# A change to a kernel

A Trainium2 kernel in raw Bass. Each change is traced through the code before it is run; then its result is given, and at the end why.

## The inputs

From the reference program:

~~~python
D_MODEL = 1024
BATCH = 1
SEQ = 256
DEPTH = 2
MIX_WIDTH = D_MODEL
CONV_CH = MIX_WIDTH // 2
CONV_GROUPS = 8
CONV_K = 31
DIFF_WIDTH = MIX_WIDTH - CONV_CH
HEAD_DIM = 64
N_DIFF_HEADS = DIFF_WIDTH // (2 * HEAD_DIM)
D_FF = 2816
NUM_BUCKETS = 32
MAX_DISTANCE = 128
BLOCK_Q = 128
EPS = 1e-6
IN_COLS = 2 * CONV_CH + 3 * DIFF_WIDTH
CHUNK = 64
N_MIXERS = 2
N_A_LAYERS = (DEPTH + 1) // 2
N_B_LAYERS = DEPTH // 2
RET_HEADS = 4
RET_QK_DIM = D_MODEL // RET_HEADS
RET_V_DIM = 2 * RET_QK_DIM
RET_V_WIDTH = RET_HEADS * RET_V_DIM
RET_IN_WIDTH = 2 * D_MODEL + 2 * RET_V_WIDTH
ROPE_BASE = 10000.0
SGU_BLOCK = 128
SGU_GROUPS = 8
SGU_FFN = 6 * D_MODEL
SGU_HALF = SGU_FFN // 2
SGU_GROUP_DIM = SGU_HALF // SGU_GROUPS
PEER_HEADS = 8
PEER_NKEYS = 128
PEER_EXPERTS = PEER_NKEYS * PEER_NKEYS
PEER_KEY_DIM = 256
PEER_HALF = PEER_KEY_DIM // 2
PEER_TOPK = 16
PEER_TOKEN_BLOCK = 128
_drawn_inputs = setup_inputs
def setup_inputs(seed=0):
    out = dict(first_inputs(seed))
    for name, value in second_inputs(seed + 1).items():
        if name != "x":
            out[name + "_2"] = value
    return out
def setup_inputs(seed=0):
    import zlib
    import numpy as np
    out = dict(_drawn_inputs(seed))
    spreads = {}
    factors = {'ffn1_norm': 3.404,
     'conv_norm': 10.678,
     'q_norm': 4.033,
     'k_norm': 4.764,
     'subln_norm': 3.705,
     'ffn2_norm': 4.675,
     'norm_mix_2': 2.771,
     'norm_ffn_2': 23.808,
     'sgu_b_in_2': 8.0,
     'sgu_ln_g_2': 27.723,
     'sgu_ln_b_2': 64.0,
     'sgu_b_s_2': 11.794}
    for name, (base, spread) in spreads.items():
        noise = np.random.default_rng([zlib.crc32(name.encode()), seed]).standard_normal(out[name].shape)
        drawn = base * np.exp(spread * noise) if base else spread * noise
        out[name] = __import__('jax').numpy.asarray(drawn.astype(out[name].dtype))
    for name, factor in factors.items():
        out[name] = (out[name] * factor).astype(out[name].dtype)
    return out
~~~

## The kernel

This version passes the check below. Parts that the changes do not touch are left out, as marked.

~~~python
import math
import numpy as np
import concourse.bass as bass
from concourse import mybir
from contextlib import ExitStack
FP = mybir.dt.float32
FR = mybir.dt.float32r
HF = mybir.dt.float16
U32 = mybir.dt.uint32
I32 = mybir.dt.int32
ALU = mybir.AluOpType
ACT = mybir.ActivationFunctionType
X = mybir.AxisListType.X
T = 256
D = 1024
KT = 8
L = 2
EPS = 1e-6
UNIT = 1024
BLK = 8
NRAW = 3
NPAIR = 4
# ... lines 23 to 50 left out
    def hit(self, *key):
        self.n += 1
        assert self.order(*key) == self.n, (key, self.order(*key), self.n)
        return self.sem
# ... lines 55 to 57 left out
    def hit(self):
        self.n += 1
        return self.sem
# ... lines 61 to 63 left out
    def wait_ge(self, signal, value):
        if value > self.seen.get(id(signal), 0):
            self.seen[id(signal)] = value
            self.e.wait_ge(signal.sem, value)
def carver(place, at=0):
    state = [at]
    def take(*shape, dt=FP):
        v = place(state[0], *shape, dt=dt)
        n = int(np.prod(shape))
        state[0] += (n if dt is not HF else (n + 1) // 2) + 7 & ~7
        return v
    return take, state
def weight_order(a):
    order, first, n = [], {}, 0
    def add(key, src, count, lo="v", n0=0):
        nonlocal n
        for i in range(n0, n0 + count):
            first.setdefault(key, n) if n0 == 0 and i == 0 else None
            order.append((src[i], lo, n))
            place[key, 2 * i], place[key, 2 * i + 1] = n, n + 1
            n += 2
    place = {}
    for l in range(L):
        add(("ffn1_gu", l), a["ffn1_gu"][l], 22)
        add(("ffn1_down", l), a["ffn1_down"][l], 11)
        add(("w_in", l), a["w_in"][l], 8)
# ... lines 90 to 94 left out
    for seen, entry in enumerate(order, 1):
# ... lines 96 to 98 left out
            n_ada += 1
    assert n_ada == 48
    order[:] = spread
# ... lines 102 to 108 stand in the diff
        add(("peer_u", l), u, NPAIRS - NTOP, "v", NTOP)
        for i in range(64):
            add(("peer_v", l), v, 1, "v", i)
            if i + NPAIRS < 64:
                add(("peer_u", l), u, 1, "v", i + NPAIRS)
    add("ret_qk", a["ret_qk"], 8)
# ... lines 115 to 118 left out
    add("sgu_v", a["sgu_v"], 12)
# ... lines 120 to 123 left out
def build(nc, a, out):
    ctx = ExitStack()
    with ctx:
        def sb(name, shape, dt=FP):
            return ctx.enter_context(nc.sbuf_tensor(name, shape, dt))[:]
# ... lines 129 to 131 left out
        hh_ = sb("h_hi", [128, KT, T], FR)
        hl_ = sb("h_lo", [128, KT, T], FR)
        sq = sb("sq", [128, 2, T])
        tmp_h = sb("tmp_h", [128, 3, T])
# ... lines 136 to 145 left out
        mod = sb("mod", [128, L, 48])
        gs = sb("gs", [128, L, 16])
# ... lines 148 to 168 left out
        def col(name, l=0):
            c, n = COLS[(name, l)]
            return cols[:, c:c + n]
        A_BIAS = NA - 4 * 384
        A_TRI = A_BIAS - D - 3 * T
        order, unit, n_units = weight_order(a)
# ... lines 175 to 189 left out
        used = signal("w_used", lambda n: n + 1)
# ... lines 191 to 195 left out
        class Banks:
            def __init__(self, ids):
                self.ids, self.at = ids, -1
            def take(self, key):
                self.at = (self.at + 1) % len(self.ids)
                i = self.ids[self.at]
                before, held[i] = held.get(i), key
                bank[key] = psum[i]
                return psum[i], before
        banks = Banks([0, 1, 2, 3, 4, 5])
# ... lines 206 to 216 left out
        x_upd = signal("x_upd", lambda q, p: 8 * (q - 1) + p + 1)
        h_hi = signal("h_hi_done", lambda q, m: 8 * q + m + 1)
        h_lo = signal("h_lo_done", lambda q, m: 8 * q + m + 1)
        n_scaled = signal("n_scaled", lambda q, m: 8 * (q - 6) + m + 1)
        dve_step = Steps(ctx.enter_context(nc.semaphore("dve_step")))
        act_step = Steps(ctx.enter_context(nc.semaphore("act_step")))
# ... lines 223 to 227 left out
        a_lo_done = signal("a_lo_done", lambda c, f: 22 * c + f + 1)
# ... lines 229 to 263 left out
        cat_lo_done = signal("cat_lo_done", lambda l, p: 8 * l + p + 1)
# ... lines 265 to 375 left out
        bias = place(A_BIAS, 4, 384)
# ... lines 377 to 381 left out
        FFN = [("ffn1", 0, 0), ("ffn2", 0, 2), ("ffn1", 1, 3), ("ffn2", 1, 5)]
# ... lines 383 to 410 left out
        rq = [carve(2, T) for _ in range(4)]
# ... lines 412 to 484 left out
        def _(e):
# ... lines 486 to 490 left out
            def loose(o, lhs, rhs, start, stop):
                e.matmul(o, lhs[0], rhs[0], start=start, stop=False, skip_group_check=True)
                e.matmul(o, lhs[0], rhs[1], start=False, stop=False, skip_group_check=True)
                return e.matmul(o, lhs[1], rhs[0], start=False, stop=stop, skip_group_check=True)
            def weights(n):
                w.wait_ge(lo_done[lo_key[n][0]], lo_key[n][1])
                return whi[:, n % NPAIR, :], wlo[:, n % NPAIR, :]
            def take(group, key):
                b, before = group.take(key)
                if before is not None:
                    w.wait_ge(*free_after(before))
                return b
            def h_part(k, cols_=slice(0, T)):
                return hh_[:, k, cols_], hl_[:, k, cols_]
            def project(q, n, o):
                wh, wl = weights(n)
                for k in range(KT):
                    c = slice(k * 128, (k + 1) * 128)
# ... lines 509 to 514 stand in the diff
                    g = unit[key, 4 * n + u]
                    wh, wl = weights(g)
                    for tt in range(2):
                        for k in range(2):
                            kk = 2 * u + k
                            c = slice(k * 512, (k + 1) * 512)
                            w.wait_ge(h_lo, h_lo(q, kk))
                            t = triple(b[tt], h_part(kk, slice(tt * 128, (tt + 1) * 128)), (wh[:, c], wl[:, c]), kk == 0, kk == KT - 1)
                        if tt == 0 and u == 3:
                            t.then_inc(rows_half.hit(r), 1)
                    t.then_inc(used.hit(g), 1)
            def sums(q, p, m):
                w.wait_ge(sq_ready, sq_ready(q, p))
                if p == 0 and q > 0:
                    w.wait_ge(rr_ready, rr_ready(q - 1))
                for tt in range(2):
                    t = e.matmul(sum_bank[:, tt:tt + 1], sq[:, m % 2, tt * 128:(tt + 1) * 128], ones[:, 0:1],
                                 start=p == 0 and tt == 0, stop=p == KT - 1, skip_group_check=True)
                t.then_inc(sq_used.hit(q, p), 1)
            def scale_row(q):
                for tt in range(2):
# ... lines 536 to 542 stand in the diff
                    for i in range(K):
                        if blk % BLK == 0:
                            wh, wl = weights(n)
                        s = slice(blk % BLK * 128, (blk % BLK + 1) * 128)
                        if m == 0:
                            w.wait_ge(*ready(i))
                        t = triple(b[:, 0:T], (wh[:, s], wl[:, s]), rhs(i), i == 0, i == K - 1)
                        blk += 1
                        if blk % BLK == 0:
                            t.then_inc(used.hit(n), 1)
                            n += 1
                        elif i == K - 1:
# ... lines 555 to 561 stand in the diff
                w.wait_ge(loads["oh"], 16)
                e.matmul(b[0:4, 0:384], relb, oh, start=True, stop=True).then_inc(hook_pe.hit(0), 1)
            def lambdas():
                b = take(banks, ("lam",))
                w.wait_ge(lam_prod, 1)
                e.matmul(b[:, 0:4], ones, lam[:, 0:4], start=True, stop=True).then_inc(hook_pe.hit(1), 1)
            def bias_tiles():
                w.wait_ge(loads["anti"], 16)
                w.wait_ge(bias_skew, 64)
                for g in range(2):
                    b = take(banks, ("hook", 1 + g))
# ... lines 573 to 579 stand in the diff
                    if c == 0 and f == 6:
                        lambdas()
# ... lines 582 to 591 stand in the diff
                def conv(count):
                    for n in taps[:count]:
                        i, k, j = 1 + n // 31, n % 31, n % 4
                        if k == 0:
                            conv.bank = take(conv_banks, ("conv", l, i))
# ... lines 597 to 600 left out
                def qk_norm(i):
                    b = take(banks, ("qkn", l, i))
                    w.wait_ge(qk_sq, qk_sq(l, i))
                    e.matmul(b, half1, msqa[i].rearrange("p a b -> p (a b)"), start=True, stop=True).then_inc(qkn_sum.hit(l, i), 1)
                def scores(hh):
                    for m in range(2):
                        b = take(banks, ("sc", l, hh, m))
# ... lines 608 to 611 left out
                def turn(hh):
                    b = take(banks, ("turn", l, hh))
# ... lines 614 to 617 left out
                def attend(hh):
                    b = take(banks, ("att", l, hh))
# ... lines 620 to 622 left out
                    e.matmul(b[:, 0:T], mv[:, 0, hh * 128:(hh + 1) * 128], aT[:, 0:256], start=True, stop=False)
                    e.matmul(b[:, 128:T], mv[:, 1, hh * 128:(hh + 1) * 128], aT[:, 256:384], start=False, stop=True).then_inc(att_done.hit(l, hh), 1)
                def finish(hh):
# ... lines 626 to 634 stand in the diff
                    b = take(banks, ("qk", l, i))
                    project(q, unit[("w_in", l), 8 + 2 * i], b[:, 0:T])
                    project(q, unit[("w_in", l), 8 + 2 * i + 1], b[:, T:2 * T])
# ... lines 638 to 659 left out
                b = take(banks, ("cf", l))
                for i in range(4):
                    w.wait_ge(cf_sq, cf_sq(l, i))
                    t = e.matmul(b[:, 0:T], ones, msqa[i][:, 1, :], start=i == 0, stop=i == 3)
# ... lines 664 to 674 stand in the diff
                for c in range(4):
                    project_rows(q, "ret_v", c, 2 + c, ("rv", c))
                def scores(hh):
                    b = take(banks, ("rsc", hh))
                    w.wait_ge(rq_rot, rq_rot(2 * hh + 1))
                    for kk in range(2):
                        e.matmul(b[:, 0:T], rk[hh][:, kk, 0:128], rq[hh][:, kk, :], start=kk == 0, stop=kk == 1)
                    for kk in range(2):
                        t = e.matmul(b[:, T:384], rk[hh][:, kk, 128:256], rq[hh][:, kk, 128:256], start=kk == 0, stop=kk == 1)
                    t.then_inc(rsc_done.hit(hh), 1)
                def attend(hh):
                    w.wait_ge(pw_ready, pw_ready(hh))
                    w.wait_ge(rv_ready, rv_ready(3, 1))
                    for e2 in range(2):
                        b = take(banks, ("ratt", hh, e2))
# ... lines 690 to 740 left out
            def peer(l):
                q = PEER_Q[l]
                ub, gb, qb = Banks([0, 1]), Banks([2, 3, 4, 5, 6]), Banks([4, 5, 6])
                scale_row(q)
                def u_pair(n):
                    b = take(ub, ("u", l, n))
                    project(q, unit[("peer_u", l), 2 * n], b[:, 0:T])
                    project(q, unit[("peer_u", l), 2 * n + 1], b[:, T:2 * T])
                def queries(n):
                    b = take(qb, ("pq", l, n))
                    project(q, unit[("peer_q", l), 2 * n], b[:, 0:T])
                    project(q, unit[("peer_q", l), 2 * n + 1], b[:, T:2 * T])
                def key_scores(n):
                    j = n % 2
                    b = take(qb, ("psc", l, n))
                    w.wait_ge(keys_in, 16 * (l + 1))
                    w.wait_ge(qT_ready, qT_ready(l, n))
                    for tt in range(2):
                        for z in range(2):
# ... lines 760 to 768 stand in the diff
                for n in range(7, NTURN):
                    u_pair(n)
                for tt in range(2):
                    b = take(gb, ("gT", l, tt))
# ... lines 773 to 778 left out
                def g_products(g):
                    j = g % 2
                    w.wait_ge(oh_ready, oh_ready(l, g))
                    for i in range(4):
                        b = take(gb, ("g", l, g, i))
# ... lines 784 to 798 left out
                for n in range(64):
                    for e2 in range(2):
                        u = 2 * n + e2
                        g = unit[("peer_v", l), u]
                        wh, wl = weights(g)
                        i = u % 4
                        w.wait_ge(p_lo_done, p_lo_done(l, u))
                        for k in range(4):
                            c, tt = slice(k // 2 * 512, (k // 2 + 1) * 512), slice(k % 2 * 128, (k % 2 + 1) * 128)
                            t = loose(acc[k], (p_hi[i][:, tt], p_lo[i][:, tt]), (wh[:, c], wl[:, c]), u == 0, u == 127)
                            if u == 127 and k < 3:
                                t.then_inc(acc_done.hit(l, k), 1)
                        t.then_inc(used.hit(g), 1)
                    if n + NPAIRS < 64:
                        u_pair(n + NPAIRS)
                for m in range(KT):
# ... lines 815 to 821 left out
                for m in range(KT):
                    sums(q + 1, m, m)
            conv_banks = Banks([6])
            w.wait_ge(consts, 1)
# ... lines 826 to 833 stand in the diff
                ffn(2 * l + 1)
            retention()
            peer(0)
            sgu()
            peer(1)
            scale_row(10)
        @block.scalar
        def _(e):
            w = Waits(e)
            split = [0]
            def w_hi_upto(n):
                while split[0] < min(n, n_units):
                    u = split[0]
                    k, half = where[u]
                    w.wait_ge(landed[k % NRAW], 16 * (k // NRAW + 1))
                    w.wait_ge(used, used(u - NPAIR))
                    e.activation(whi[:, u % NPAIR, :], raw(k, half), ACT.Copy).then_inc(hi_done.hit(u), 1)
                    split[0] += 1
            def square(q, p, m):
                if q > 0:
                    w.wait_ge(x_upd, x_upd(q, p))
                w.wait_ge(sq_used, sq_used(q, p) - 2)
                e.activation(sq[:, m % 2, :], x[:, m, :], ACT.Square).then_inc(sq_ready.hit(q, p), 1)
            def h_split(q, m, gains):
                e.activation(hh_[:, m, :], x[:, m, :], ACT.Copy, scale=gains[:, m:m + 1]).then_inc(h_hi.hit(q, m), 1)
            def token_scale(q):
                w.wait_ge(sq_used, sq_used(q, KT - 1))
                e.activation(rcol, sum_bank[:, 0:2], ACT.Sqrt, scale=1.0 / D, bias=epsc[:, 0:1]).then_inc(rc_sqrt.hit(q), 1)
                w.wait_ge(rr_sum, rr_sum(q))
                e.activation(rr, sum_bank[:, 128:384], ACT.Copy).then_inc(rr_ready.hit(q), 1)
            def rows(key, n):
                for u in range(4):
                    w_hi_upto(unit[key, 4 * n + u] + NPAIR)
            def pair(key, n):
                w_hi_upto(unit[key, 2 * n + 1] + NPAIR)
# ... lines 869 to 886 stand in the diff
                def a_split(f):
                    w.wait_ge(gu_mul, gu_mul(c, f))
                    e.activation(a_hi[:, f, :], sg[f % 2][:, 0], ACT.Copy).then_inc(a_hi_done.hit(c, f), 1)
                for f in range(22):
# ... lines 891 to 893 left out
                    if c == 3 and f == 4:
                        for n, z in enumerate((1, 0)):
                            w.wait_ge(sin_ready, sin_ready(n))
                            e.activation(tri[:, z, :], w0, ACT.Sin).then_inc(sin_done.hit(n), 1)
                    pair((f"{which}_gu", l), f)
                    if f >= 1:
                        a_split(f - 1)
                    w_hi_upto(unit[(f"{which}_gu", l), 2 * f + 1] + 1 + NPAIR)
# ... lines 902 to 905 left out
            def mixer(l, gains):
                q = (1, 4)[l]
                taps = list(range(62))
                def conv(count):
                    for n in taps[:count]:
# ... lines 911 to 913 left out
                        e.activation(mdiag[j], ident, ACT.Copy, scale=tap(l, k, i)).then_inc(diag_ready.hit(l, n), 1)
                        if k == 30:
                            w.wait_ge(conv_mm, conv_mm(l, n))
                            e.activation(my[:, i, :], bank["conv", l, i][:, 0:T], ACT.Identity, bias=col("conv_b", l)[:, i:i + 1]).then_inc(y_done.hit(l, i), 1)
                    del taps[:count]
                def qk_norm(i):
# ... lines 920 to 922 left out
                    e.activation(mrs[i % 2], bank["qkn", l, i], ACT.Sqrt, scale=1.0 / 64, bias=epsc[:, 0:1]).then_inc(qkn_sqrt.hit(l, i), 1)
# ... lines 924 to 930 left out
                def turn(hh):
# ... lines 932 to 934 left out
                    e.activation(maT[hh % 2], bank["turn", l, hh][:, 0:384], ACT.Copy).then_inc(aT_ready.hit(l, hh), 1)
# ... lines 936 to 938 left out
                def finish(hh):
# ... lines 940 to 944 left out
                    e.activation(mrs[hh % 2][:, 0:T], bank["fin", l, hh][:, 0:T], ACT.Sqrt, scale=1.0 / 128, bias=epsc[:, 0:1]).then_inc(fin_sqrt.hit(l, hh), 1)
                    w.wait_ge(fin_scaled, fin_scaled(l, hh))
                    e.activation(cat_hi[:, 4 + hh, :], mct[hh % 2], ACT.Copy).then_inc(cat_hi_done.hit(l, hh), 1)
# ... lines 948 to 968 left out
                e.activation(mv[:, 0, :], bank["v", l, 0], ACT.Copy, scale=rcol[:, 0:1]).then_inc(v_ready.hit(l, 0), 1)
                w.wait_ge(*unit_after(("w_v", l), 3))
                e.activation(mv[:, 1, :], bank["v", l, 1], ACT.Copy, scale=rcol[:, 1:2]).then_inc(v_ready.hit(l, 1), 1)
# ... lines 972 to 990 left out
                e.activation(mrs[0][:, T:2 * T], bank["cf", l][:, 0:T], ACT.Sqrt, scale=1.0 / 512, bias=epsc[:, 0:1]).then_inc(cf_sqrt.hit(l), 1)
                for i in range(4):
                    w.wait_ge(cf_scaled, cf_scaled(l, i))
                    e.activation(my[:, i, :], my[:, i, :], ACT.Silu).then_inc(act_step.hit(), 1)
                    w.wait_ge(act_step, act_step.n)
                    e.activation(cat_hi[:, i, :], my[:, i, :], ACT.Copy).then_inc(cat_hi_done.hit(l, 4 + i), 1)
                out_project(q + 1, ("w_out", l), 8, gains)
            def retention():
# ... lines 999 to 1003 left out
                for c in range(4):
                    rows("ret_v", c)
                    for tt in range(2):
                        w.wait_ge(*((rows_half, rows_half(2 + c)), unit_after("ret_v", 4 * c + 3))[tt])
                        e.activation(rv[:, tt, c * 512:(c + 1) * 512], bank["rv", c, tt], ACT.Copy).then_inc(rv_ready.hit(c, tt), 1)
                def finish(hh):
# ... lines 1010 to 1012 left out
                    e.activation(rrs[hh % 2], bank["rfin", hh][:, 0:T], ACT.Sqrt, scale=1.0 / 512, bias=epsc[:, 0:1]).then_inc(rfin_sqrt.hit(hh), 1)
                    for e2 in range(2):
                        o = 4 * hh + 2 * e2
                        w.wait_ge(rf_mul, rf_mul(hh, e2))
                        e.activation(rc_hi[:, o:o + 2, :], rtmp[e2][:, 0], ACT.Copy).then_inc(rcat_hi.hit(hh, e2), 1)
# ... lines 1018 to 1032 left out
            def sgu():
                q = 8
                w.wait_ge(x_upd, x_upd(q, 7))
# ... lines 1036 to 1046 left out
                def z_tiles(n):
                    for c in (2 * n, 2 * n + 1):
                        w.wait_ge(sz_mul, sz_mul(c))
                        e.activation(z_hi[:, c, :], szt[c % 3], ACT.Copy).then_inc(z_hi_done.hit(c), 1)
                for n in range(12):
                    pair("sgu_u", n)
                    w.wait_ge(*unit_after("sgu_u", 2 * n + 1))
                    for z in range(2):
                        t = e.activation(su[:, 2 * n + z, :], bank["su", n][:, z * T:(z + 1) * T], ACT.Gelu_apprx_tanh,
                                         bias=col("sgu_b_in_2")[:, 2 * n + z:2 * n + z + 1])
# ... lines 1057 to 1065 left out
                    if n in (1, 3):
                        tt = n // 2
                        w.wait_ge(ln_var, ln_var(tt))
                        e.activation(sst[:, 28 + tt:29 + tt], sst[:, 28 + tt:29 + tt], ACT.Sqrt, scale=1.0 / 3072, bias=epsc[:, 0:1]).then_inc(ln_std.hit(tt), 1)
# ... lines 1070 to 1074 left out
            def peer(l):
                q = PEER_Q[l]
                w.wait_ge(x_upd, x_upd(q, 7))
# ... lines 1078 to 1086 left out
                def queries(n):
                    pair(("peer_q", l), n)
                    w.wait_ge(*unit_after(("peer_q", l), 2 * n + 1))
                    if n >= 2:
                        w.wait_ge(psc_done, psc_done(l, n - 2))
                    e.activation(qT[n % 2].rearrange("p a b -> p (a b)"), bank["pq", l, n], ACT.Copy).then_inc(qT_ready.hit(l, n), 1)
                def key_scores(n):
# ... lines 1094 to 1096 left out
                    e.activation(S[n % 2].rearrange("p a b c -> p (a b c)"), bank["psc", l, n], ACT.Copy).then_inc(S_ready.hit(l, n), 1)
# ... lines 1098 to 1109 left out
                for tt in range(2):
# ... lines 1111 to 1114 left out
                    e.activation(gT[:, sl], b[:, 256:384], ACT.Copy, scale=32768.0).then_inc(ijg_ready.hit(l, tt), 1)
# ... lines 1116 to 1123 left out
                for g in range(16):
# ... lines 1125 to 1127 left out
                    for i in range(4):
                        w.wait_ge(g_done, g_done(l, g, i))
                        e.activation(stage[g % 2][:, :, 4 * i:4 * i + 4], bank["g", l, g, i].rearrange("p (t i) -> p i t", t=4),
                                     ACT.Copy, scale=1.0 / 32768).then_inc(G_ready.hit(l, g, i), 1)
# ... lines 1132 to 1141 left out
                def products(n):
                    for e2 in range(2):
                        k = 2 * n + e2
                        w.wait_ge(rg_mul, rg_mul(l, n))
                        if k >= 4:
                            w.wait_ge(*unit_after(("peer_v", l), k - 4))
                        e.activation(p_hi[k % 4], R[:, (2 * n) % NRING + e2, :], ACT.Copy).then_inc(p_hi_done.hit(l, k), 1)
# ... lines 1149 to 1151 left out
                for n in range(64):
                    if n < 63:
                        products(n + 1)
                    for e2 in range(2):
                        w_hi_upto(unit[("peer_v", l), 2 * n + e2] + NPAIR)
                    if n + NPAIRS < 64:
                        u_pair(n + NPAIRS)
                for k in range(2):
                    w.wait_ge(acc_done, acc_done(l, k))
                    e.activation(orow[:, k, 0:512], acc[k], ACT.Copy).then_inc(orow_a.hit(l, k), 1)
                for m in range(KT):
                    square(q + 1, m, m)
            e.dma_start(x, a["x"]).then_inc(loads["x"].sem, 16)
            e.dma_start(cols, a["cols"]).then_inc(loads["cols"].sem, 16)
            e.dma_start(ident, a["ident"]).then_inc(loads["ident"].sem, 16)
            e.dma_start(half1, a["half1"]).then_inc(loads["half"].sem, 16)
            e.dma_start(crow, a["c_2"].partition_broadcast(128)).then_inc(loads["c"].sem, 16)
            e.dma_start(iof, a["iota"]).then_inc(loads["iota"].sem, 16)
            e.dma_start(relb, a["rel_bias"]).then_inc(loads["relb"].sem, 16)
            e.dma_start(oh, a["onehot"]).then_inc(loads["oh"].sem, 16)
            e.dma_start(anti, a["anti"]).then_inc(loads["anti"].sem, 16)
# ... lines 1173 to 1183 stand in the diff
                ffn(2 * l + 1, col("ffn1_norm", 1) if l == 0 else None)
            retention()
            peer(0)
# ... lines 1187 to 1190 left out
        def _(e):
            w = Waits(e)
            split = [0, 0]
            def w_lo_upto(n):
                while split[0] < min(n, n_units):
                    k, half, lo, m = halves[split[1]]
                    split[1] += 1
                    if lo == "ada":
                        w.wait_ge(landed[k % NRAW], 16 * (k // NRAW + 1))
                        w.wait_ge(silu_c, 1)
                        e.tensor_tensor_reduce(raw(k, half), raw(k, half), crow, 1.0, 0.0, ALU.mult, ALU.add,
                                               mod[:, m // 48, m % 48:m % 48 + 1]).then_inc(ada_done.hit(m), 1)
                        continue
                    if lo == "v":
                        w.wait_ge(hi_done, hi_done(m))
                        e.tensor_tensor(wlo[:, m % NPAIR, :], raw(k, half), whi[:, m % NPAIR, :].bitcast(FP), ALU.subtract).then_inc(w_lo_dve.hit(m), 1)
                    split[0] = m + 1
# ... lines 1208 to 1217 left out
            def h_split(q, m, gains):
                w.wait_ge(h_hi, h_hi(q, m))
                e.scalar_tensor_tensor(hl_[:, m, :], x[:, m, :], gains[:, m:m + 1], hh_[:, m, :].bitcast(FP), ALU.mult, ALU.subtract).then_inc(h_lo.hit(q, m), 1)
            def rows(key, n):
                for u in range(4):
                    w_lo_upto(unit[key, 4 * n + u] + NPAIR)
            def pair(key, n):
                w_lo_upto(unit[key, 2 * n + 1] + NPAIR)
            def out_project(q, key, K, scale, gains=None, c=None):
                for m in range(KT):
                    w_lo_upto(unit[key, 0] + ((m + 1) * K - 1) // BLK + NPAIR)
# ... lines 1229 to 1242 stand in the diff
                        e.scalar_tensor_tensor(dst[:, m, :], x[:, m, :], gains[:, m:m + 1], rr, ALU.mult, ALU.mult).then_inc(fin_ready.hit(m), 1)
                        continue
                    if m >= 3:
                        w.wait_ge(h_lo, h_lo(q, m - 3))
                    e.scalar_tensor_tensor(tmp_h[:, m % 3, :], x[:, m, :], gains[:, m:m + 1], rr, ALU.mult, ALU.mult).then_inc(n_scaled.hit(q, m), 1)
                    if m >= 1:
                        lower(m - 1)
                if dst is None:
                    lower(KT - 1)
# ... lines 1252 to 1254 left out
            def lambdas():
                e.tensor_tensor(lam[:, 0:4], col("lam_q"), col("lam_k"), ALU.mult).then_inc(lam_prod.hit(), 1)
                w.wait_ge(lam_exp, 1)
                step(e.tensor_tensor(lam[:, 8:10], lam[:, 6:8], lam[:, 4:6], ALU.subtract))
# ... lines 1259 to 1263 left out
            def bias_tiles():
                for g in range(2):
# ... lines 1266 to 1268 left out
                    e.tensor_copy(bias[:, 2 * g:2 * g + 2, 0:128], b3[:, :, 128:256]).then_inc(hook_free.hit(1 + g), 1)
# ... lines 1270 to 1300 left out
            def ffn(c, gains):
                which, l, q = FFN[c]
                token_scale(q)
                def activate(f):
# ... lines 1305 to 1307 left out
                    e.tensor_tensor(a_lo[:, f, :], sg[f % 2][:, 0], a_hi[:, f, :].bitcast(FP), ALU.subtract).then_inc(a_lo_done.hit(c, f), 1)
                w.wait_ge(rr_ready, rr_ready(q))
                for f in range(22):
# ... lines 1311 to 1321 left out
                    w.wait_ge(*unit_after((f"{which}_gu", l), 2 * f + 1))
# ... lines 1323 to 1327 left out
            def mixer(l, gains):
# ... lines 1329 to 1340 left out
                def qk_norm(i):
# ... lines 1342 to 1346 left out
                    e.scalar_tensor_tensor(mqk[:, i, 1, :], mqk[:, i, 1, :], col("k_norm", l), r[:, T:2 * T], ALU.mult, ALU.mult).then_inc(qk_normed.hit(l, i), 1)
                def scores(hh):
                    for m in range(2):
                        c = hh * 4 + m * 2
                        w.wait_ge(sc_done, sc_done(l, hh, m))
                        e.scalar_tensor_tensor(ms[hh][:, m, :], bank["sc", l, hh, m][:, 0:384], 0.125, bias[:, hh, :], ALU.mult, ALU.add).then_inc(sc_biased.hit(l, hh, m), 1)
# ... lines 1353 to 1367 left out
                def finish(hh):
# ... lines 1369 to 1374 left out
                    e.tensor_tensor(cat_lo[:, 4 + hh, :], mct[hh % 2], cat_hi[:, 4 + hh, :].bitcast(FP), ALU.subtract).then_inc(cat_lo_done.hit(l, hh), 1)
# ... lines 1376 to 1378 left out
                for i in range(4):
                    pair(("w_in", l), i)
                    w.wait_ge(*unit_after(("w_in", l), 2 * i + 1))
# ... lines 1382 to 1388 left out
                for i in range(4):
                    pair(("w_in", l), 4 + i)
                    w.wait_ge(*unit_after(("w_in", l), 8 + 2 * i + 1))
# ... lines 1392 to 1416 left out
                for i in range(4):
                    e.scalar_tensor_tensor(my[:, i, :], my[:, i, :], col("conv_norm", l)[:, i:i + 1], r, ALU.mult, ALU.mult).then_inc(cf_scaled.hit(l, i), 1)
                for i in range(4):
                    w.wait_ge(cat_hi_done, cat_hi_done(l, 4 + i))
                    e.tensor_tensor(cat_lo[:, i, :], my[:, i, :], cat_hi[:, i, :].bitcast(FP), ALU.subtract).then_inc(cat_lo_done.hit(l, 4 + i), 1)
                out_project(q + 1, ("w_out", l), 8, 1.0, gains)
            def modulation():
                w.wait_ge(ada_done, ada_done(95))
                for l in range(L):
                    step(e.tensor_tensor(mod[:, l, :], mod[:, l, :], col("ada_b_2", l), ALU.add))
                stepped()
                for l in range(L):
                    for z, (name, c) in enumerate((("norm_mix_2", 8), ("norm_ffn_2", 32))):
                        t = e.scalar_tensor_tensor(gs[:, l, 8 * z:8 * z + 8], mod[:, l, c:c + 8], 1.0, col(name, l), ALU.add, ALU.mult)
                t.then_inc(mod_done.hit(), 1)
# ... lines 1432 to 1438 stand in the diff
                    j = n % 2
                    pair("ret_qk", n)
                    w.wait_ge(*unit_after("ret_qk", 2 * n + 1))
                    if n >= 2:
                        w.wait_ge(rq_rot, rq_rot(n - 2))
                    b3 = bank["rq", n].rearrange("p (a b) -> p a b", a=2)
# ... lines 1445 to 1447 left out
                    e.tensor_tensor(dst[:, 0, :], rtmp[j][:, 0, 0, :], rtmp[j][:, 0, 1, :], ALU.subtract)
                    e.tensor_tensor(dst[:, 1, :], rtmp[j][:, 1, 0, :], rtmp[j][:, 1, 1, :], ALU.add).then_inc(rq_rot.hit(n), 1)
                for c in range(4):
                    rows("ret_v", c)
                def finish(hh):
# ... lines 1453 to 1465 left out
                    for e2 in range(2):
                        o = 4 * hh + 2 * e2
                        w.wait_ge(rcat_hi, rcat_hi(hh, e2))
                        e.tensor_tensor(rc_lo[:, o:o + 2, :], rtmp[e2][:, 0], rc_hi[:, o:o + 2, :].bitcast(FP), ALU.subtract).then_inc(rcat_lo.hit(hh, e2), 1)
# ... lines 1470 to 1475 left out
                    if n % 2 == 0 and n >= 2:
                        finish(n // 2 - 1)
                finish(3)
# ... lines 1479 to 1485 stand in the diff
                    for tt in range(2):
                        w.wait_ge(*((rows_half, rows_half(6 + c)), unit_after("sgu_v", 4 * c + 3))[tt])
                        e.tensor_tensor(sv[:, tt, c * 512:(c + 1) * 512], bank["sv", c, tt], sbin[:, c * 512:(c + 1) * 512], ALU.add).then_inc(sv_bias.hit(c, tt), 1)
                    if c == 1:
# ... lines 1490 to 1496 left out
                        for t_c in range(24):
                            t = e.scalar_tensor_tensor(stb[:, t_c, :], srs[:, t_c // 3, :], col("sgu_ln_b_2")[:, t_c:t_c + 1], sbs[:, t_c // 3, :], ALU.mult, ALU.add)
# ... lines 1499 to 1516 left out
                def z_tiles(n):
# ... lines 1518 to 1531 left out
                    for c in two:
                        w.wait_ge(z_hi_done, z_hi_done(c))
                        e.tensor_tensor(z_lo[:, :, c * 128:(c + 1) * 128], szt[c % 3].rearrange("p (a b) -> p a b", a=2),
                                        z_hi[:, c, :].bitcast(FP).rearrange("p (a b) -> p a b", a=2), ALU.subtract).then_inc(z_lo_done.hit(c), 1)
# ... lines 1536 to 1541 left out
                for n in range(7, 12):
                    z_tiles(n)
                out_project(q + 1, "sgu_out", 24, mod[:, 1, 16:24])
# ... lines 1545 to 1551 stand in the diff
                for n in range(8):
                    j = n % 2
                    Sj, S2j, vj = S[j], S2[j], vals[j]
# ... lines 1555 to 1598 left out
                for tt in range(2):
                    e.tensor_tensor(gx8[tt], best[tt], best[tt][:, :, 0:1].broadcast_to([128, 8, 16]), ALU.subtract).then_inc(gx_sub.hit(l, tt), 1)
# ... lines 1601 to 1658 left out
                def products(n):
# ... lines 1660 to 1664 left out
                    for e2 in range(2):
                        k = 2 * n + e2
                        w.wait_ge(p_hi_done, p_hi_done(l, k))
                        e.tensor_tensor(p_lo[k % 4], R[:, ir + e2, :], p_hi[k % 4].bitcast(FP), ALU.subtract).then_inc(p_lo_done.hit(l, k), 1)
                products(0)
                for n in range(64):
                    if n < 63:
                        products(n + 1)
                    for e2 in range(2):
                        w_lo_upto(unit[("peer_v", l), 2 * n + e2] + NPAIR)
                    if n + NPAIRS < 64:
                        pair(("peer_u", l), n + NPAIRS)
                for k in range(2):
                    w.wait_ge(*((acc_done, acc_done(l, 2)), unit_after(("peer_v", l), 127))[k])
                    e.tensor_copy(orow[:, k, 512:1024], acc[2 + k]).then_inc(orow_v.hit(l, k), 1)
                for m in range(KT):
                    w.wait_ge(o_turned, o_turned(l, m | 1))
                    e.scalar_tensor_tensor(x[:, m, :], psum[m // 2][:, m % 2 * T:(m % 2 + 1) * T], mod[:, l, 40 + m:41 + m],
                                           x[:, m, :], ALU.mult, ALU.add).then_inc(x_upd.hit(q + 1, m), 1)
            e.memset(ones, 1.0).then_inc(consts.hit(0), 1)
            e.memset(epsc[:, 0:1], EPS)
            e.memset(epsc[:, 1:2], 0.0).then_inc(consts.hit(1), 1)
            w.wait_ge(loads["iota"], 16)
            e.tensor_copy(iota, iof[:, 0:128])
# ... lines 1689 to 1696 stand in the diff
                ffn(2 * l + 1, col("ffn1_norm", 1) if l == 0 else None)
            modulation()
            retention()
# ... lines 1700 to 1702 left out
            norm(10, col("norm_final_2"), dst=fin)
        @block.gpsimd
        def _(e):
            w = Waits(e)
            def conv(l):
# ... lines 1708 to 1710 left out
                e.tensor_scalar(my[:, i, :], mu_[:, i, 0:T], tap(l, 0, i), col("conv_b", l)[:, i:i + 1], ALU.mult, ALU.add).then_inc(conv_p.hit(l, 0), 1)
# ... lines 1712 to 1717 left out
            def peer(l):
                q, seen = PEER_Q[l], 0
                for k, half, lo, n in halves:
                    if lo == "p" and unit[("peer_q", l), 0] <= n <= unit[("peer_v", l), 127]:
# ... lines 1722 to 1726 left out
                        if seen == NPAIR:
                            w.wait_ge(x_upd, x_upd(q, 7))
# ... lines 1729 to 1739 left out
            w.wait_ge(x_upd, x_upd(5, 7))
            e.dma_start(dm, a["decay"]).then_inc(decay_in.sem, 16)
            e.dma_start(posi, a["positions_2"].partition_broadcast(128)).then_inc(pos_in.sem, 16)
            peer(0)
            peer(1)
        @block.sync
# ... lines 1746 to 1754 stand in the diff
                    else:
                        w.wait_ge(lo_done[before], lo_key[m + 1][1])
                e.dma_start(raw_t[:, k % NRAW, :], src).then_inc(landed[k % NRAW].sem, 16)
            for m in range(KT):
                w.wait_ge(fin_ready, fin_ready(m))
                e.dma_start(out[:, m, :], fin[:, m, :]).then_inc(stored.sem, 16)
            w.wait_ge(stored, 16 * KT)
# ... lines 1762 to 1766 left out
def kernel(**inputs):
# ... lines 1768 to 1773 left out
    def blocks(w):
        K, M = w.shape
        t = w.reshape(K // 128, 128, M // 128, 128).transpose(2, 0, 1, 3).reshape(-1, 2 * BLK, 128, 128)
        return _np.ascontiguousarray(t.transpose(0, 2, 1, 3)).reshape(-1, 128, 2048)
    def mix(*ws):
        K = ws[0].shape[0]
# ... lines 1780 to 1867 left out
~~~

## The check

Each version is built for the chip and then run in the instruction-level simulator with its race detector on. The run must end, and the outputs must be finite and agree with the reference within bounds. A version can fail by a data race, a semaphore race, a deadlock, NaN or inf, wrong values, a read of memory that it has not written, or a refusal by the build. The simulator fills memory that was never written with NaN and refuses most reads of bytes that still belong to an earlier tile. The race detector takes semaphore waits and drains, with what follows from them, as order. Queue order serves between TensorE's matmuls and transposes, except in the row-tile case below; on another engine it does not order a compute instruction's write after an earlier compute instruction's read, whatever the distance. It also counts as data races, when nothing orders them, two engines on one PSUM bank and 32-partition quadrant, reads included; two matmuls from different row tiles of one tiling mode into one bank and quadrant; and two Pool instructions in which different Q7 cores both read or both write the same 16 partitions, the cores being counted from each operand's start partition. A wait on an engine's compute instruction covers its earlier compute instructions. Most reads of SBUF or PSUM bytes last written under another tensor's name are refused, padding included.

## Change 1, to the kernel above

~~~diff
--- before.py
+++ after.py
@@ -102,7 +102,7 @@
     def add_peer(l):
         u, v = a["peer_u"][l], a["peer_v"][l]
         for i in range(8):
-            add(("peer_q", l), a["peer_q"][l], 1, "p", i)
+            add(("peer_q", l), a["peer_q"][l], 1, "v" if i < 2 else "p", i)
             if i >= 1:
                 add(("peer_u", l), u, 1, "p", i - 1)
         add(("peer_u", l), u, NTOP - 7, "p", 7)
@@ -509,6 +509,17 @@
                     w.wait_ge(h_lo, h_lo(q, k))
                     t = triple(o, (wh[:, c], wl[:, c]), h_part(k), k == 0, k == KT - 1)
                 t.then_inc(used.hit(n), 1)
+            def project_pairs(q, key, n, outs):
+                for k in range(KT):
+                    c = slice(k * 128, (k + 1) * 128)
+                    for z, o in enumerate(outs):
+                        for half in range(2):
+                            g = unit[key, 2 * (n + z) + half]
+                            wh, wl = weights(g)
+                            w.wait_ge(h_lo, h_lo(q, k))
+                            t = loose(o[:, half * T:(half + 1) * T], (wh[:, c], wl[:, c]), h_part(k), k == 0 and half == 0, k == KT - 1)
+                            if k == KT - 1:
+                                t.then_inc(used.hit(g), 1)
             def project_rows(q, key, n, r, name):
                 b = [take(banks, (*name, tt)) for tt in range(2)]
                 for u in range(4):
@@ -536,7 +547,7 @@
                     w.wait_ge(rd_ready, rd_ready(q, tt))
                     t = e.matmul(sum_bank[:, 128 + tt * 128:256 + tt * 128], ones, rdiag[:, tt, :], start=True, stop=True)
                 t.then_inc(rr_sum.hit(q), 1)
-            def out_project(q, key, K, rhs, ready, c=None):
+            def out_project(q, key, K, rhs, ready, c=None, last=True):
                 n, blk = unit[key, 0], 0
                 for m in range(KT):
                     b = take(banks, ("out", q, m))
@@ -555,7 +566,8 @@
                             t.then_inc(down_done.hit(c, m), 1)
                     if m >= 1:
                         sums(q, m - 1, m - 1)
-                sums(q, KT - 1, KT - 1)
+                if last:
+                    sums(q, KT - 1, KT - 1)
             def bias_rows():
                 b = take(banks, ("hook", 0))
                 w.wait_ge(loads["relb"], 16)
@@ -573,7 +585,6 @@
                     e.matmul(b, anti, skew[:, g * 512:(g + 1) * 512], start=True, stop=True).then_inc(hook_pe.hit(2 + g), 1)
             def ffn(c):
                 which, l, q = FFN[c]
-                scale_row(q)
                 for f in range(22):
                     if c == 0 and f == 2:
                         bias_rows()
@@ -582,10 +593,16 @@
                     if c == 0 and f == 12:
                         bias_tiles()
                     b = take(banks, ("gu", c, f))
+                    if f == 0:
+                        project_pairs(q, (f"{which}_gu", l), 0, [b])
+                        for m in range(0 if c == 0 else KT - 1, KT):
+                            sums(q, m, m)
+                        scale_row(q)
+                        continue
                     project(q, unit[(f"{which}_gu", l), 2 * f], b[:, 0:T])
                     project(q, unit[(f"{which}_gu", l), 2 * f + 1], b[:, T:2 * T])
                 out_project(q + 1, (f"{which}_down", l), 22, lambda i: (a_hi[:, i, :], a_lo[:, i, :]),
-                            lambda i: (a_lo_done, a_lo_done(c, i)), c)
+                            lambda i: (a_lo_done, a_lo_done(c, i)), c, last=c == 3)
             def mixer(l):
                 q = (1, 4)[l]
                 taps = list(range(62))
@@ -626,9 +643,13 @@
                     b = take(banks, ("fin", l, hh))
                     w.wait_ge(att_sq, att_sq(l, hh))
                     e.matmul(b[:, 0:T], ones, msqa[hh][:, 0, :], start=True, stop=True).then_inc(fin_sum.hit(l, hh), 1)
-                scale_row(q)
                 for i in range(4):
                     b = take(banks, ("glu", l, i))
+                    if i == 0:
+                        project_pairs(q, ("w_in", l), 0, [b])
+                        sums(q, KT - 1, KT - 1)
+                        scale_row(q)
+                        continue
                     project(q, unit[("w_in", l), 2 * i], b[:, 0:T])
                     project(q, unit[("w_in", l), 2 * i + 1], b[:, T:2 * T])
                 for i in range(4):
@@ -664,11 +685,12 @@
                 t.then_inc(cf_sum.hit(l), 1)
                 heads = (4, 5, 6, 7, 0, 1, 2, 3)
                 out_project(q + 1, ("w_out", l), 8, lambda i: (cat_hi[:, heads[i], :], cat_lo[:, heads[i], :]),
-                            lambda i: (cat_lo_done, cat_lo_done(l, i)))
+                            lambda i: (cat_lo_done, cat_lo_done(l, i)), last=False)
             def retention():
                 q = 6
                 scale_row(q)
-                for n in range(8):
+                project_pairs(q, "ret_qk", 0, [take(banks, ("rq", n)) for n in range(2)])
+                for n in range(2, 8):
                     b = take(banks, ("rq", n))
                     project(q, unit["ret_qk", 2 * n], b[:, 0:T])
                     project(q, unit["ret_qk", 2 * n + 1], b[:, T:2 * T])
@@ -760,9 +782,10 @@
                             t = e.matmul(b[:, (2 * tt + z) * 128:(2 * tt + z + 1) * 128], qT[j][:, z, tt * 128:(tt + 1) * 128],
                                          keys[:, 2 * n + z, :], start=True, stop=True)
                     t.then_inc(psc_done.hit(l, n), 1)
-                queries(0)
+                project_pairs(q, ("peer_q", l), 0, [take(qb, ("pq", l, n)) for n in range(2)])
                 for n in range(1, 8):
-                    queries(n)
+                    if n > 1:
+                        queries(n)
                     key_scores(n - 1)
                     u_pair(n - 1)
                 key_scores(7)
@@ -826,8 +849,6 @@
             w.wait_ge(loads["ident"], 16)
             w.wait_ge(loads["half"], 16)
             w.wait_ge(loads["x"], 16)
-            for m in range(KT):
-                sums(0, m, m)
             for l in range(L):
                 ffn(2 * l)
                 mixer(l)
@@ -869,18 +890,19 @@
             def out_project(q, key, K, gains=None):
                 for m in range(KT):
                     w_hi_upto(unit[key, 0] + ((m + 1) * K - 1) // BLK + NPAIR)
-                    w_hi_upto(unit[key, 0] + (m + 1) * K // BLK + NPAIR)
+                    if m < KT - 1:
+                        w_hi_upto(unit[key, 0] + (m + 1) * K // BLK + NPAIR)
+                    if gains is not None:
+                        w.wait_ge(x_upd, x_upd(q, m))
+                        h_split(q, m, gains)
                     square(q, m, m)
-                    if gains is not None:
-                        h_split(q, m, gains)
+                w_hi_upto(unit[key, 0] + K + NPAIR)
             def norm(q, shifts):
                 token_scale(q)
                 for m in range(KT):
                     o = tmp_h[:, m % 3, :]
                     w.wait_ge(n_scaled, n_scaled(q, m))
-                    e.activation(o, o, ACT.Identity, bias=shifts[:, m:m + 1]).then_inc(act_step.hit(), 1)
-                    w.wait_ge(act_step, act_step.n)
-                    e.activation(hh_[:, m, :], o, ACT.Copy).then_inc(h_hi.hit(q, m), 1)
+                    e.activation(hh_[:, m, :], o, ACT.Identity, bias=shifts[:, m:m + 1]).then_inc(h_hi.hit(q, m), 1)
             def ffn(c, gains):
                 which, l, q = FFN[c]
                 token_scale(q)
@@ -1173,11 +1195,14 @@
             w.wait_ge(consts, 2)
             w.wait_ge(loads["cols"], 16)
             w.wait_ge(loads["x"], 16)
+            w_hi_upto(2)
+            for m in range(KT):
+                h_split(0, m, col("ffn1_norm", 0))
+            for m in range(KT):
+                square(0, m, m)
+            w_hi_upto(4)
             w.wait_ge(loads["c"], 16)
             e.activation(crow, crow, ACT.Silu).then_inc(silu_c.hit(), 1)
-            for m in range(KT):
-                square(0, m, m)
-                h_split(0, m, col("ffn1_norm", 0))
             for l in range(L):
                 ffn(2 * l, col("mix_norm", l))
                 mixer(l, col("ffn2_norm", l))
@@ -1229,14 +1254,18 @@
                     s = scale if isinstance(scale, float) else scale[:, m:m + 1]
                     w.wait_ge(*out_after(c, key, K, m))
                     e.scalar_tensor_tensor(x[:, m, :], bank["out", q, m][:, 0:T], s, x[:, m, :], ALU.mult, ALU.add).then_inc(x_upd.hit(q, m), 1)
-                    w_lo_upto(unit[key, 0] + (m + 1) * K // BLK + NPAIR)
+                    if m < KT - 1:
+                        w_lo_upto(unit[key, 0] + (m + 1) * K // BLK + NPAIR)
                     if gains is not None:
                         h_split(q, m, gains)
-            def norm(q, gains, dst=None):
+                if gains is not None:
+                    w_lo_upto(unit[key, 0] + K + NPAIR)
+            def norm(q, gains, shifts=None, dst=None):
                 token_scale(q)
                 def lower(m):
                     w.wait_ge(h_hi, h_hi(q, m))
-                    e.tensor_tensor(hl_[:, m, :], tmp_h[:, m % 3, :], hh_[:, m, :].bitcast(FP), ALU.subtract).then_inc(h_lo.hit(q, m), 1)
+                    e.scalar_tensor_tensor(hl_[:, m, :], tmp_h[:, m % 3, :], shifts[:, m:m + 1], hh_[:, m, :].bitcast(FP),
+                                           ALU.add, ALU.subtract).then_inc(h_lo.hit(q, m), 1)
                 w.wait_ge(rr_ready, rr_ready(q))
                 for m in range(KT):
                     if dst is not None:
@@ -1432,7 +1461,7 @@
                 w.wait_ge(mod_done, 1)
             def retention():
                 q = 6
-                norm(q, gs[:, 0, 0:8])
+                norm(q, gs[:, 0, 0:8], mod[:, 0, 0:8])
                 w.wait_ge(tri_done, 1)
                 for n in range(8):
                     dst = (rq if n % 2 == 0 else rk)[n // 2]
@@ -1479,7 +1508,7 @@
                 out_project(q + 1, "ret_out", 16, mod[:, 0, 16:24])
             def sgu():
                 q = 8
-                norm(q, gs[:, 1, 0:8])
+                norm(q, gs[:, 1, 0:8], mod[:, 1, 0:8])
                 for c in range(6):
                     rows("sgu_v", c)
                     w.wait_ge(s_bv, 16)
@@ -1545,7 +1574,7 @@
             def peer(l):
                 q = PEER_Q[l]
                 BIG = -3.0e38
-                norm(q, gs[:, l, 8:16])
+                norm(q, gs[:, l, 8:16], mod[:, l, 24:32])
                 four = [(tt, z) for tt in range(2) for z in range(2)]
                 def flat(v, tt):
                     return v[:, tt].rearrange("p z c -> p (z c)")
@@ -1689,8 +1718,10 @@
             e.tensor_copy(iota16, iof[:, 128:144]).then_inc(iota_set.hit(), 1)
             w.wait_ge(loads["cols"], 16)
             w.wait_ge(loads["x"], 16)
+            w_lo_upto(2)
             for m in range(KT):
                 h_split(0, m, col("ffn1_norm", 0))
+            w_lo_upto(4)
             for l in range(L):
                 ffn(2 * l, col("mix_norm", l))
                 mixer(l, col("ffn2_norm", l))
@@ -1746,9 +1777,9 @@
         def _(e):
             w = Waits(e)
             for k, (src, lo, n) in enumerate(order):
-                if k < NRAW:
+                if 0 < k < NRAW:
                     w.wait_ge(loads["x"], 16)
-                else:
+                elif k >= NRAW:
                     _, before, m = order[k - NRAW]
                     if before == "ada":
                         w.wait_ge(ada_done, ada_done(2 * m + 1))
~~~

### Trace

1. The hunks in order.
- weight_order: `peer_q` items 0 and 1 go from "p" (Pool) to "v" (DVE) for `wlo`.
- PE: new `project_pairs`, k outermost, holding 2 or 4 weight units.
- PE `out_project`: `last` flag over `sums(q, 7, 7)`.
- PE `ffn`, `mixer`: first bank through `project_pairs`, then the sums and `scale_row`.
- PE `retention`, `peer`: two banks at once, so four units.
- ACT `out_project`: `h_split` precedes `square`, and the last weight prefetch comes at the end. ACT `norm`: one activation.
- ACT start: `w_hi_upto(2)`, splits, squares, `w_hi_upto(4)`, then Silu.
- DVE `out_project`: prefetch at m = 7 only with gains. DVE `norm`: adds `shifts`; three callers changed.
- DVE start: `w_lo_upto(2)`, splits, `w_lo_upto(4)`.
- sync: DMA 0 no longer waits for x.

2. PSUM bits in `project_pairs`. For one bank, `start` is `k == 0 and half == 0`; half 1 goes to columns 256..511 with start False. The Trainium skill's PSUM page says a `first_mm` matmul clears the bits of the whole 2 KiB bank on its quadrants, and a matmul without it overwrites where the bit is clear. Half 1 at k = 0 therefore overwrites, and its second and third products add. At k = 7 both halves have 24 products. With two outputs the banks differ. The values hold.

3. Does `used.hit(g)` keep its asserted order `n + 1`? Hits occur at k = 7, z then half: g, g+1, g+2, g+3. Each sits on that unit's last matmul, so slot `g % 4` is released only after its last read. `unit_after(..., 1)` covers both halves of bank z = 0, and later writes at z = 1 are in another bank. It closes.

4. Deferred sums. `last` is False for ffn c = 0, 1, 2 and both `w_out`; each next stage runs `sums(q, 7, 7)` before `scale_row`. For c = 3 it is True and retention adds none. For c = 0 all eight run in ffn. `sq_used` goes p = 0..7 once per q. ACT `square(q, 7)` needs sq_used(q, 5), which PE gives inside the out loop. Orders agree.

5. ACT `h_split` before `square`: does the write of `hh_` overtake PE reads? The new `w.wait_ge(x_upd, x_upd(q, m))` comes first; x_upd follows out bank m on PE, after every earlier projection, and DVE's earlier reads of `hh_` precede it. DVE then waits `h_hi`. No race there.

6. Startup. DVE handles units 0 and 1, then h_split for m = 0..7 against ACT's h_hi. PE's f = 0 needs only units 0, 1 and h_lo(0, 7). ACT's squares from m = 2 need PE sums, which follow. Silu comes after them; an ada item inside DVE's `w_lo_upto(4)`, if there were one, would wait for it without holding PE back. The spread lines that place ada items are left out, so an ada item before unit 0 cannot be excluded, but nothing printed shows one. DMA 0 writes an unused raw slot.

7. `norm`. ACT reads tmp_h + shift into `hh_`; DVE computes (tmp_h + shift) − hh, the same sum. Slot m % 3 is rewritten after h_lo(m − 3), which followed h_hi(m − 3), hence ACT's read. `mod` is ordered by `stepped()` before its consumers; slices 0:8 and 24:32 sit beside scales 8 and 32 and gates 16 and 40. The final call passes `dst=fin` by name. It closes.

8. Weight supply for gains stages. DVE ends with `w_lo_upto(unit[key, 0] + K + NPAIR)`. For K = 22 this is unit+26, so four units of the next stage, two of them needed at once. ACT ends at the same bound. Enough.

9. Weight supply for stages without gains. At m = 7 DVE's only call is `((m + 1) * K - 1) // BLK + NPAIR`. For ffn c = 3 that is 21 + 4 = 25: next-stage units R, R+1, R+2, but not R+3. Retention's `project_pairs` needs R..R+3 already at k = 0. DVE later calls `pair("ret_qk", 0)`, bound R + 5: it writes R+3 first, then waits hi_done(R+4), which needs used(R). PE has its four by then, so no cycle. `sgu_v` starts with `rows` and uses one unit at a time; also safe.

10. The same for peer. For `ret_out`, K = 16: 15 + 4 = 19, with P = unit+16, so P, P+1, P+2. For `sgu_out`, K = 24: 23 + 4 = 27, again up to P+2. P..P+3 are `peer_q` items 0 and 1, contiguous in the order and now "v", so Pool skips them (`if lo == "p"`). Who writes `wlo` of P+3? ACT does give hi P+3 through its unconditional last call, but the matching DVE call is under `if gains is not None`, and ret_out and sgu_out pass none.

11. Is there a later DVE call before PE needs it? `norm` as printed has none. `peer` then enters `for n in range(8)` over `Sj, S2j, vj`, the scores that ACT copies as `S_ready`; its body is left out. Before the change these units were Pool's, so this loop needed no weight call for them, and the diff adds none.

12. Following that through: PE at k = 0, z = 1, half = 1 waits lo_done for P+3. No query finishes, so ACT's qT and S never come. DVE's top-k on S[0] then waits on S, with the P+3 subtraction not yet issued. PE waits for DVE, DVE for ACT, ACT for PE. This is a cycle unless an unseen line in that loop makes the call ahead of its first wait.

13. Weighing. Arithmetic, PSUM, sums and hazards on `hh_`, `tmp_h` and slots close. The one gap is P+3's low half on entry to peer(0), met on every schedule if no unseen call fills it. Going by the printed lines, the forecast is a hang in peer(0).

Verdict before the run: it deadlocks (chance of passing: 40 in 100).

### Result

The version deadlocked.

~~~text
DeadlockException: Deadlock detected!
simulate(): machine quiescent with 63 timeline(s) still parked — deadlock:
  core 0 I-10796: parked on SemWait { wait: SyncWait { sync_type: semaphore, id: 104, ant_name: Some("w_lo_done_dve"), wait_mode: sem_ge_imm, wait_value: Some(388), wait_reg: None }, receive_overhead_ns: 29 }
  core 0 
~~~

## Trying a fix

Steps 10 to 12 found it: `w_lo_done_dve` at 388 is likely 384 earlier DVE units plus P..P+3. The message is cut there. Moving `peer_q` off Pool likely also delays Pool's `seen == NPAIR` to P+7, past ACT's `queries(1)` bound, P+6.

~~~diff
--- before.py
+++ after.py
@@ -1259,6 +1259,5 @@
                     if gains is not None:
                         h_split(q, m, gains)
-                if gains is not None:
-                    w_lo_upto(unit[key, 0] + K + NPAIR)
+                w_lo_upto(unit[key, 0] + K + NPAIR)
             def norm(q, gains, shifts=None, dst=None):
                 token_scale(q)
@@ -1756,5 +1755,5 @@
                         t.then_inc(w_lo_pool.hit(n), 1)
                         seen += 1
-                        if seen == NPAIR:
+                        if seen == 1:
                             w.wait_ge(x_upd, x_upd(q, 7))
                             w.wait_ge(iota_set, 1)
~~~

DVE now writes R+3 or P+3 before leaving every `out_project`; ACT's equal bound supplies `hi_done`, and the last projection releases the slot. Pool's first unit is now P+4, so its block opens once that unit is done, which ACT's `queries(0)` allows. The risk is in the left-out Pool lines: what the block starts and whether another line counts on four units. Bits, sums and hazards were traced and look sound. Chance of passing: 72 in 100.

The patched version passed the check.

The run confirms that the deadlock is gone and no other failure was found in the simulator; the patched version was not run on a chip. The unconditional DVE call cures it. For stages without gains it returns to the old m = 7 bound; the rest of the change stays. The `seen == 1` hunk guesses at left-out Pool and ACT lines, and its need is unproven. DVE's `norm`, ahead of its first wait, is another place for the call.

## Why change 1 failed

The rule comes from the code: every producer of a prefetched unit must issue it before its own first wait on anything that the unit's consumer yields only after it has read that unit. Before the change DVE's unconditional m = 7 call had the bound `(m + 1) * K // BLK + NPAIR`, first unit + K + 4 on every branch. The first four units of `peer_q` were Pool's besides, and `queries(0)` used only two, one after the other.

By the code, a chip would hang too: the waits are real semaphore waits (not run).

The trace in hindsight. Steps 10 to 12 decided it. Recounted, the bounds 25, 19 and 27, the 24 products and the pair bound R + 5 all hold. Steps 11 and 12 rested on the left-out loop body, and the wait in the message shows that no call there came in time. Step 9's finding that retention is safe agrees with it, since R+3 would likely be only the 324th. Step 6's doubt about an ada item before unit 0 is settled for the simulator: the run got far past the start. The trace did not follow the move of units into Pool's `seen == NPAIR` count, so step 13's "The one gap" was not established. No run showed a second fault, but the patched version passed with both hunks in place, so the runs do not settle whether there was one.

To carry over. When a change makes a consumer hold several prefetched weight units at once or moves a unit to another engine's converter, recompute the last lookahead bound on each producing engine along every branch, including the call without gains.
